# A change to a kernel

A Trainium2 kernel in Tile for eight cores. Each change is traced through the code before it is run; then its result is given, and at the end why.

## The inputs

From the reference program:

~~~python
D_MODEL = 1024
BATCH = 1
SEQ = 2048
DEPTH = 2
CHUNK = 64
HEAD_DIM = 64
ROPE_THETA = 10000.0
EPS = 1e-6
NEG_INF = -1e30
A_Q_HEADS = 8
A_KV_HEADS = 2
A_WINDOW = 128
A_WIN_CHUNKS = A_WINDOW // CHUNK
B_HEADS = 8
B_PREV_CHUNKS = 8
B_MAX_REL = 128
C_HEADS = 8
C_V_DIM = 2 * HEAD_DIM
Q_BLOCK = 128
A_Q = A_Q_HEADS * HEAD_DIM
A_KV = A_KV_HEADS * HEAD_DIM
A_W = A_Q
B_W = B_HEADS * HEAD_DIM
EVEN_IN = A_Q + 2 * A_KV + A_W + 4 * B_W
EVEN_MIX = A_W + B_W
C_QK = C_HEADS * 2 * HEAD_DIM
C_W = C_HEADS * C_V_DIM
ODD_IN = 2 * C_QK + 2 * C_W
N_EVEN = (DEPTH + 1) // 2
N_ODD = DEPTH // 2
EVEN_SIZES = (A_Q, A_KV, A_KV, A_W, B_W, B_W, B_W, B_W)
kernel_name = "chunk_causal_hybrid_swa_relbias_diffattn"
_drawn_inputs = setup_float32
def setup_float32(seed: int = 0) -> dict:
    key = jax.random.key(0)
    ks = jax.random.split(key, 24)
    f32 = jnp.float32
    def gain(k, shape):
        return jnp.ones(shape, f32) + 0.02 * jax.random.normal(k, shape, f32)
    return {
        "x": jax.random.normal(ks[0], (BATCH, SEQ, D_MODEL), f32),
        "ev_norm": gain(ks[1], (N_EVEN, D_MODEL)),
        "ev_w_in": jax.random.normal(ks[2], (N_EVEN, D_MODEL, EVEN_IN), f32) * D_MODEL ** -0.5,
        "ev_w_out": jax.random.normal(ks[3], (N_EVEN, EVEN_MIX, D_MODEL), f32) * EVEN_MIX ** -0.5,
        "ev_a_q_norm": gain(ks[4], (N_EVEN, HEAD_DIM)),
        "ev_a_k_norm": gain(ks[5], (N_EVEN, HEAD_DIM)),
        "ev_a_sinks": jax.random.normal(ks[6], (N_EVEN, A_Q_HEADS), f32),
        "ev_b_q_norm": gain(ks[7], (N_EVEN, HEAD_DIM)),
        "ev_b_k_norm": gain(ks[8], (N_EVEN, HEAD_DIM)),
        "ev_b_rel_bias": 0.5 * jax.random.normal(ks[9], (N_EVEN, B_HEADS, 2 * B_MAX_REL + 1), f32),
        "od_norm": gain(ks[10], (N_ODD, D_MODEL)),
        "od_w_in": jax.random.normal(ks[11], (N_ODD, D_MODEL, ODD_IN), f32) * D_MODEL ** -0.5,
        "od_w_out": jax.random.normal(ks[12], (N_ODD, C_W, D_MODEL), f32) * C_W ** -0.5,
        "od_q_norm": gain(ks[13], (N_ODD, HEAD_DIM)),
        "od_k_norm": gain(ks[14], (N_ODD, HEAD_DIM)),
        "od_lambda_q1": 0.1 * jax.random.normal(ks[15], (N_ODD, HEAD_DIM), f32),
        "od_lambda_k1": 0.1 * jax.random.normal(ks[16], (N_ODD, HEAD_DIM), f32),
        "od_lambda_q2": 0.1 * jax.random.normal(ks[17], (N_ODD, HEAD_DIM), f32),
        "od_lambda_k2": 0.1 * jax.random.normal(ks[18], (N_ODD, HEAD_DIM), f32),
        "od_subln": gain(ks[19], (N_ODD, C_V_DIM)),
    }
def setup_float32(seed=0):
    import zlib
    import numpy as np
    out = dict(_drawn_inputs(seed))
    spreads = {}
    factors = {'ev_norm': 8.0,
     'ev_a_q_norm': 8.0,
     'ev_a_k_norm': 8.0,
     'ev_a_sinks': 8.0,
     'ev_b_q_norm': 8.0,
     'ev_b_k_norm': 8.0,
     'ev_b_rel_bias': 2.875,
     'od_norm': 3.695,
     'od_q_norm': 7.012,
     'od_k_norm': 7.223,
     'od_lambda_q1': 2.692,
     'od_lambda_k1': 3.707,
     'od_lambda_q2': 2.876,
     'od_lambda_k2': 5.849,
     'od_subln': 8.0}
    for name, (base, spread) in spreads.items():
        noise = np.random.default_rng([zlib.crc32(name.encode()), seed]).standard_normal(out[name].shape)
        drawn = base * np.exp(spread * noise) if base else spread * noise
        out[name] = __import__('jax').numpy.asarray(drawn.astype(out[name].dtype))
    for name, factor in factors.items():
        out[name] = (out[name] * factor).astype(out[name].dtype)
    return out
def setup_inputs():
    return {k: jnp.asarray(v).astype(jnp.bfloat16) for k, v in setup_float32(0).items()}
~~~

## The kernel

This version passes the check below.

~~~python
import math
import numpy as np
import concourse.bass as bass
import concourse.tile as tile
from concourse import mybir
from concourse.masks import make_identity
F32 = mybir.dt.float32
F16 = mybir.dt.float16
BF16 = mybir.dt.bfloat16
ACT = mybir.ActivationFunctionType
ALU = mybir.AluOpType
AX = mybir.AxisListType
S, D, P, NT = 2048, 1024, 128, 16
EPS = 1e-6
BIG = 60000.0
GROUPS = [list(range(8))]
EVEN_OFF = dict(aq=0, ak=512, av=640, ag=768, bq=1280, bk=1792, bv=2304, bg=2816)
def input_shard_spec():
    eight = ("core_a", "core_b", "hbm")
    return {
        "ev_a_sinks": (None, eight),
        "ev_b_rel_bias": (None, eight, None),
    }
def _tables():
    inv = 1.0 / (10000.0 ** (np.arange(0, 64, 2, dtype=np.float32) / np.float32(64)))
    ang = np.arange(S, dtype=np.float32)[:, None] * inv[None, :].astype(np.float32)
    cos, sin = np.cos(ang).astype(np.float32), np.sin(ang).astype(np.float32)
    tok = lambda a: np.ascontiguousarray(a.reshape(NT, P, 32).transpose(1, 0, 2))
    ch = np.arange(S) // 64
    oh16 = (ch[None, :] % 16 == np.arange(16)[:, None]).astype(np.float32)
    oh32 = (ch[None, :] == np.arange(32)[:, None]).astype(np.float32)
    qa = np.zeros((16, S), np.float32)
    qb = np.zeros((32, S), np.float32)
    for t in range(NT):
        for cq in (2 * t, 2 * t + 1):
            cols = slice(cq * 64, cq * 64 + 64)
            okA = {(cq - j) % 16 for j in range(3)}
            okB = {(cq - j) % 16 for j in range(9)}
            for j in range(16):
                qa[j, cols] = 0.0 if j in okA else -BIG
                qb[j, cols] = 0.0 if j in okB else -BIG
            for c in range(2 * t - 8, 2 * t - 2):
                qb[16 + c % 16, cols] = 1.0
    qc = np.where(np.arange(32)[:, None] <= ch[None, :], 0.0, -BIG).astype(np.float32)
    auxA = np.stack([qa, oh16 * BIG], 1)
    auxB = np.stack([qb, np.concatenate([oh16 * BIG, oh16], 0)], 1)
    auxC = np.zeros((64, 2, S), np.float32)
    auxC[0, 1] = 1.0
    auxC[1:33] = np.stack([qc, oh32 * BIG], 1)
    return tok(cos), tok(sin), auxA.astype(np.float16), auxB.astype(np.float16), auxC.astype(np.float16)
def kernel(tc, ins, outs):
    nc = tc.nc
    out = outs[0]
    cos_np, sin_np, auxA_np, auxB_np, auxC_np = _tables()
    cos_d = nc.inline_tensor(cos_np, name="cos_tab")
    sin_d = nc.inline_tensor(sin_np, name="sin_tab")
    auxA_d = nc.inline_tensor(auxA_np, name="aux_a")
    auxB_d = nc.inline_tensor(auxB_np, name="aux_b")
    auxC_d = nc.inline_tensor(auxC_np, name="aux_c")
    lam_init = 0.8 - 0.6 * math.exp(-0.3)
    V, A, G, PE = nc.vector, nc.scalar, nc.gpsimd, nc.tensor
    pid = nc.partition_id()
    from contextlib import ExitStack
    with ExitStack() as es:
        es.enter_context(nc.allow_non_contiguous_dma(reason="small gathers"))
        es.enter_context(nc.allow_low_precision(reason="fp16 operands"))
        cst = es.enter_context(tc.tile_pool(name="cst", bufs=1))
        wk = es.enter_context(tc.tile_pool(name="wk", bufs=3))
        sm = es.enter_context(tc.tile_pool(name="sm", bufs=6))
        l1s = ExitStack()
        l1p = l1s.enter_context(tc.tile_pool(name="l1p", bufs=1))
        es.enter_context(tc.manual_schedule(engines={mybir.EngineType.PE, mybir.EngineType.Activation, mybir.EngineType.DVE, mybir.EngineType.Pool}))
        xo = cst.tile([P, 2, D], BF16, name="xo")
        nc.sync.dma_start(out=xo[:, 0, :], in_=ins["x"][0, bass.ds(pid * 128, 128), :])
        g1 = cst.tile([P, D], BF16, name="g1", tag="gd")
        A.dma_start(out=g1[:], in_=ins["ev_norm"][0].partition_broadcast(P))
        nc.sync.dma_start(out=xo[:, 1, :], in_=ins["x"][0, bass.ds(pid * 128 + 1024, 128), :])
        mhalf = cst.tile([P, 4], F32, name="mhalf")
        V.memset(mhalf[:], -0.5)
        warm = cst.tile([P, 1], F32, name="warm")
        A.activation(warm[:], mhalf[:, 0:1], ACT.Exp)
        QKa = l1p.tile([P, 2, S], F16, name="QKa")
        QKb = l1p.tile([P, 2, S], F16, name="QKb")
        V.memset(QKa[64:128], 0.0)
        V.memset(QKb[0:64], 0.0)
        rt2 = []
        def bload(ap1d, n, name):
            t = cst.tile([P, n], BF16, name=name)
            nc.sync.dma_start(out=t[:], in_=ap1d.partition_broadcast(P))
            return t
        gaq = bload(ins["ev_a_q_norm"][0], 64, "gaq")
        gak = bload(ins["ev_a_k_norm"][0], 64, "gak")
        gbq = bload(ins["ev_b_q_norm"][0], 64, "gbq")
        gbk = bload(ins["ev_b_k_norm"][0], 64, "gbk")
        gq2 = bload(ins["od_q_norm"][0], 64, "gq2")
        gk2 = bload(ins["od_k_norm"][0], 64, "gk2")
        cosT = cst.tile([P, NT, 32], F32, name="cosT", tag="yr0")
        sinT = cst.tile([P, NT, 32], F32, name="sinT", tag="yr1")
        nc.sync.dma_start(out=cosT[:], in_=cos_d[:])
        nc.sync.dma_start(out=sinT[:], in_=sin_d[:])
        w1 = cst.tile([P, 8, 512], BF16, name="w1")
        w1v = ins["ev_w_in"][0].rearrange("(k p) n -> p k n", p=P)
        kvh = (pid // 4) * 64
        hq = pid * 64
        secs = [("aq", hq), ("bq", hq), ("ak", kvh), ("bk", hq), ("av", kvh), ("bv", hq), ("ag", hq), ("bg", hq)]
        for j, (nm, off) in enumerate(secs):
            nc.sync.dma_start(out=w1[:, :, j * 64:(j + 1) * 64], in_=w1v[:, :, bass.ds(off + EVEN_OFF[nm], 64)])
        idb = cst.tile([P, P], BF16, name="idb")
        make_identity(nc, idb[:])
        idh = cst.tile([P, P], F16, name="idh")
        V.tensor_copy(idh[:], idb[:])
        QK2 = cst.tile([P, 2, 2, S], F16, name="QK2")
        hT = [cst.tile([P, 1024], F16, name=f"hT{h}") for h in range(2)]
        yT = [cst.tile([P, 8, 128], F16, name=f"yT{h}") for h in range(2)]
        x2 = cst.tile([P, 2, D], F32, name="x2")
        def rms_scale(dst, ssq, inv_n, eps, n):
            t = sm.tile([P, n], F32, name="rms_t", tag=f"rms{n}")
            V.tensor_scalar(t[:], ssq, inv_n, eps, ALU.mult, ALU.add)
            G.tensor_tensor(dst, t[:], mhalf[:, 0:n], ALU.pow)
        def a2a(src, dst):
            with tc.collective(replica_groups=GROUPS, shared_outs=[dst[:]], sems=1) as cc:
                (recv,) = cc.sems
                inc = cc.remote_dma_broadcast_einops(dst[:], src[:], remote_sem=recv, rearrange="R p S c -> S p R c")
                cc.wait_inc(recv, inc, acquire=[dst[:]])
        def gather(src, dst):
            with tc.collective(replica_groups=GROUPS, shared_outs=[dst[:]], sems=1) as cc:
                (recv,) = cc.sems
                inc = cc.remote_dma_broadcast_einops(dst[:], src[:], remote_sem=recv, repeat="R p f -> S p R f")
                cc.wait_inc(recv, inc, acquire=[dst[:]])
        pst = ExitStack()
        ps_ = pst.enter_context(tc.tile_pool(name="ps1", bufs=1, space=bass.MemoryType.PSUM))
        class PS:
            def tile(self, shape, dt, name=None, tag=None):
                tag = tag or name
                return ps_.tile(shape, dt, name=name, tag=tag, bufs={"pj": 2, "S": 2}.get(tag, 1))
        ps = PS()
        hn = {}
        nsq = {}
        def power(h, n):
            if n == 0:
                nsq[h] = (wk.tile([P, D], F16, name="h16", bufs=1), sm.tile([P, 2], F32, name="ss4"))
            h16, ss = nsq[h]
            c = slice(n * 512, (n + 1) * 512)
            A.activation(h16[:, c], x2[:, h, c], ACT.Square, accum_out=ss[:, n:n + 1])
        def norm_a(h):
            h16, ss = nsq[h]
            st_ = sm.tile([P, 1], F32, name="ss2")
            V.tensor_tensor(st_[:], ss[:, 0:1], ss[:, 1:2], ALU.add)
            rs = sm.tile([P, 1], F32, name="rs2")
            rms_scale(rs[:], st_[:], 1.0 / D, EPS, 1)
            hn[h] = (h16, rs)
        def norm_b(src, gain, h):
            h16, rs = hn[h]
            V.scalar_tensor_tensor(h16[:], src, rs[:], gain[:], ALU.mult, ALU.mult)
            hn[h] = h16
        def spread(h, dst, tag="pt"):
            h16 = hn[h]
            th = ps.tile([P, 8, P], F16, name="thp", tag=tag)
            for k in range(8):
                PE.transpose(th[:, k, :], h16[:, k * P:(k + 1) * P], idh[:])
            A.copy(hT[h][:], th[:].rearrange("p k c -> p (k c)"))
            gather(hT[h], dst)
        hA1 = [cst.tile([P, 8, 1024], F16, name=f"hB{h}", tag=f"xh{h}") for h in range(2)]
        rs0 = []
        for h in range(2):
            ss = sm.tile([P, 1], F32, name="ss2")
            A.activation(hT[h][:], xo[:, h, :], ACT.Square, accum_out=ss[:])
            rs0.append(sm.tile([P, 1], F32, name="rs2"))
            rms_scale(rs0[h][:], ss[:], 1.0 / D, EPS, 1)
        for h in range(2):
            h16 = wk.tile([P, D], F16, name="h16", bufs=1)
            th = ps.tile([P, 8, P], F16, name="thp", tag=("pt", "x")[h])
            for n in range(2):
                c = slice(n * 512, (n + 1) * 512)
                V.scalar_tensor_tensor(h16[:, c], xo[:, h, c], rs0[h][:], g1[:, c], ALU.mult, ALU.mult)
                for k in range(4 * n, 4 * n + 4):
                    PE.transpose(th[:, k, :], h16[:, k * P:(k + 1) * P], idh[:])
                A.copy(hT[h][:, c], th[:, 4 * n:4 * n + 4].rearrange("p k c -> p (k c)"))
            gather(hT[h], hA1[h])
            if h == 0:
                V.memset(QKa[64:65, 0, 0:1], 0.0)
                V.memset(QKb[0:1, 0, 0:1], 0.0)
        nc.sync.dma_start(out=QKa[64:80], in_=auxA_d[:])
        nc.sync.dma_start(out=QKb[0:32], in_=auxB_d[:])
        rel = ins["ev_b_rel_bias"]
        T = nc.dram_tensor("rel_ext", [1, 384], BF16)
        r1 = rel[0, 0:1, :]
        nc.sync.dma_start(out=T[0:1, 0:256], in_=r1[:, 1:257])
        nc.sync.dma_start(out=T[0, 256:383].unsqueeze(1), in_=r1[0, 256:257].partition_broadcast(127))
        biasn = l1p.tile([P, 256], BF16, name="biasn")
        hk = l1p.tile([P, 256], BF16, name="hk")
        cfb = cst.tile([P, 1], BF16, name="cfb")
        V.memset(cfb[:], 1.0)
        nc.sync.dma_start(out=cfb[16:32], in_=r1[0, 256:257].partition_broadcast(16))
        sinkb = cst.tile([P, 1], BF16, name="sinkb")
        nc.sync.dma_start(out=sinkb[:], in_=ins["ev_a_sinks"][0].partition_broadcast(P))
        nc.sync.dma_start(out=hk[:], in_=bass.AP(T[:].tensor, 0, [[1, P], [1, 256]]))
        def rope_tables(gq, gk, nm, pool):
            g = cst.tile([P, 2, 64], F32, name="gt" + nm)
            gn = cst.tile([P, 2, 64], F32, name="gn" + nm)
            V.tensor_scalar(g[:, 0, :], gq[:], 0.125, None, ALU.mult)
            V.tensor_copy(g[:, 1, :], gk[:])
            V.tensor_scalar(gn[:, :, 0:32], g[:, :, 32:64], -1.0, None, ALU.mult)
            V.tensor_copy(gn[:, :, 32:64], g[:, :, 0:32])
            c = pool.tile([P, NT, 2, 64], F32, name="C" + nm)
            s = pool.tile([P, NT, 2, 64], F32, name="Sn" + nm)
            def piece(j, n):
                tab, gg, dst = ((cosT, g, c), (sinT, gn, s))[n]
                V.tensor_tensor(
                    dst[:, :, j, :].rearrange("p t (h d) -> p t h d", h=2),
                    tab[:].unsqueeze(2).to_broadcast([P, NT, 2, 32]),
                    gg[:, j, :].rearrange("p (h d) -> p h d", h=2).unsqueeze(1).to_broadcast([P, NT, 2, 32]),
                    ALU.mult)
            return c, s, [lambda j=j, n=n: piece(j, n) for j in range(2) for n in range(2)]
        C1, S1, pieces = rope_tables(gaq, gak, "1", l1p)
        rt2.extend(rope_tables(gq2, gk2, "2", cst))
        for f in pieces + rt2[2]:
            f()
        gb = cst.tile([P, 2, 64], F32, name="gb")
        V.tensor_scalar(gb[:, 0, :], gbq[:], 0.125, None, ALU.mult)
        V.tensor_copy(gb[:, 1, :], gbk[:])
        sink = cst.tile([P, 1], F32, name="sink")
        nsk = cst.tile([P, 2], F32, name="nsk")
        def biases():
            V.tensor_scalar(QKb[0:32, 0, :], QKb[0:32, 0, :], cfb[0:32], None, ALU.mult)
            V.tensor_copy(biasn[:], hk[:, ::-1])
            V.tensor_copy(sink[:], sinkb[:])
            V.memset(nsk[:], 3.0e38)
            V.tensor_scalar(nsk[:, 0:1], sinkb[:], -1.0, None, ALU.mult)
        w2 = cst.tile([P, 8, 512], BF16, name="w2")
        wo1 = cst.tile([P, 8, D], BF16, name="wo1", tag="wo")
        g2 = cst.tile([P, D], BF16, name="g2", tag="gd")
        sub = cst.tile([P, 1], BF16, name="sub")
        subs = cst.tile([P, 1], F32, name="subs")
        nlam = cst.tile([P, 1], F32, name="nlam")
        lqs = [cst.tile([P, 64], BF16, name="l" + n) for n in ("q1", "k1", "q2", "k2")]
        def late_loads():
            for t, n in zip(lqs, ("q1", "k1", "q2", "k2")):
                nc.sync.dma_start(out=t[:], in_=ins["od_lambda_" + n][0].partition_broadcast(P))
            nc.sync.dma_start(out=sub[:], in_=ins["od_subln"][0].rearrange("(p o) -> p o", o=1))
            V.memset(wo1[:, 0, 0:1], 0.0)
            for h in range(2):
                nc.sync.dma_start(out=wo1[h * 64:h * 64 + 64],
                                  in_=ins["ev_w_out"][0, h * 512:h * 512 + 512, :].rearrange("(r p) n -> p r n", p=64))
            nc.sync.dma_start(out=g2[:], in_=ins["od_norm"][0].partition_broadcast(P))
            w2v = ins["od_w_in"][0].rearrange("(k p) n -> p k n", p=P)
            for j in range(4):
                nc.sync.dma_start(out=w2[:, :, j * 128:(j + 1) * 128], in_=w2v[:, :, bass.ds(pid * 128 + j * 1024, 128)])
            for m in range(2):
                nc.sync.dma_start(out=QK2[64 - 64 * m:128 - 64 * m, m], in_=auxC_d[:])
        lsum = cst.tile([P, 2], F32, name="lsum")
        lexp = cst.tile([P, 2], F32, name="lexp")
        ltmp = cst.tile([P, 2, 64], F32, name="ltmp")
        def lambdas(n):
            if n == 0:
                G.tensor_scalar(subs[:], sub[:], 0.5 * (1.0 - lam_init), None, ALU.mult)
                for j in range(2):
                    G.tensor_tensor(ltmp[:, j], lqs[2 * j][:], lqs[2 * j + 1][:], ALU.mult)
            elif n == 1:
                for j in range(2):
                    A.activation(ltmp[:, j], ltmp[:, j], ACT.Copy, accum_out=lsum[:, j:j + 1])
                A.activation(lexp[:], lsum[:], ACT.Exp)
            else:
                G.tensor_tensor(nlam[:], lexp[:, 1:2], lexp[:, 0:1], ALU.subtract)
                G.tensor_scalar(nlam[:], nlam[:], -lam_init, None, ALU.add)
        yr = []
        V1 = l1p.tile([P, NT, 128], F16, name="V1")
        V2 = cst.tile([P, NT, 130], F16, name="V2")
        V.memset(V2[:, :, 128:130], 1.0)
        SG = cst.tile([P, NT, 128], F16, name="SG")
        hA = [cst.tile([P, 8, 1024], F16, name=f"hA{h}", tag=f"xh{h}") for h in range(2)]
        def qk_norm(pj, eps):
            sq = wk.tile([P, 256], F32, name="sq", bufs=2)
            A.activation(sq[:], pj[:, 0:256], ACT.Square)
            ss = sm.tile([P, 4], F32, name="ss")
            V.tensor_reduce(ss[:], sq[:].rearrange("p (g d) -> p g d", g=4), AX.X, ALU.add)
            rs = sm.tile([P, 4], F32, name="rs")
            rms_scale(rs[:], ss[:], 1.0 / 64, eps, 4)
            qn = wk.tile([P, 4, 64], F32, name="qn", bufs=2)
            V.tensor_tensor(qn[:], pj[:, 0:256].rearrange("p (g d) -> p g d", g=4),
                            rs[:].unsqueeze(2).to_broadcast([P, 4, 64]), ALU.mult)
            return qn
        def put_qk(ps, qk16, dlo, dhi, t):
            tq = ps.tile([P, 2, P], F16, name="tq", tag="x")
            for j in range(2):
                PE.transpose(tq[:, j, :], qk16[:, j * 128:(j + 1) * 128], idh[:])
            c = slice(t * P, (t + 1) * P)
            V.tensor_copy(dlo[0:64, :, c], tq[0:64])
            A.copy(dhi[64:128, :, c], tq[64:128])
        st = {}
        dr = {}
        def live(t):
            return 0 <= t < NT
        def project1(t, ks):
            if not live(t):
                return
            if ks[0] == 0:
                st[t] = dict(pj=ps.tile([P, 512], F32, name="pj"))
            pj = st[t]["pj"]
            for k in ks:
                PE.matmul(pj[:], hA1[t // 8][:, t % 8, k * P:(k + 1) * P], w1[:, k, :], start=(k == 0), stop=(k == 7))
        def squares1(t):
            if not live(t):
                return
            d = st[t]
            d["sq"] = wk.tile([P, 256], F32, name="sq", bufs=2)
            A.activation(d["sq"][:], d["pj"][:, 0:256], ACT.Square)
        def gates1(t):
            if not live(t):
                return
            d = st[t]
            A.activation(V1[:, t, :], d["pj"][:, 256:384], ACT.Copy, scale=0.5)
            d["th"] = wk.tile([P, 128], F32, name="th", bufs=2)
            A.activation(d["th"][:], d["pj"][:, 384:512], ACT.Tanh, scale=0.5)
            ss = sm.tile([P, 4], F32, name="ss")
            V.tensor_reduce(ss[:], d["sq"][:].rearrange("p (g d) -> p g d", g=4), AX.X, ALU.add)
            d["rs"] = sm.tile([P, 4], F32, name="rs")
            rms_scale(d["rs"][:], ss[:], 1.0 / 64, EPS, 4)
        def swish1(t):
            if not live(t):
                return
            d = st[t]
            d["sg"] = wk.tile([P, 128], F32, name="sg", bufs=6)
            V.scalar_tensor_tensor(d["sg"][:], d["th"][:], 1.0, d["pj"][:, 384:512], ALU.add, ALU.mult)
        def rotate1(t):
            if not live(t):
                return
            d = st[t]
            qn = wk.tile([P, 4, 64], F32, name="qn", bufs=2)
            V.tensor_tensor(qn[:], d["pj"][:, 0:256].rearrange("p (g d) -> p g d", g=4),
                            d["rs"][:].unsqueeze(2).to_broadcast([P, 4, 64]), ALU.mult)
            qk16 = wk.tile([P, 2, 2, 64], F16, name="qk16")
            q4 = qn[:].rearrange("p (a b) d -> p a b d", a=2)
            G.tensor_tensor(qk16[:, :, 1, :], q4[:, :, 1, :], gb[:], ALU.mult)
            t1 = wk.tile([P, 2, 64], F32, name="t1", bufs=2)
            t2 = wk.tile([P, 2, 64], F32, name="t2", bufs=2)
            G.tensor_tensor(t1[:], q4[:, :, 0, :], C1[:, t], ALU.mult)
            for h in range(2):
                G.tensor_tensor(t2[:, :, h * 32:h * 32 + 32], q4[:, :, 0, 32 - h * 32:64 - h * 32],
                                S1[:, t, :, h * 32:h * 32 + 32], ALU.mult)
            G.tensor_tensor(qk16[:, :, 0, :], t1[:], t2[:], ALU.add)
            d["qk"] = qk16
        def turn1(t):
            if live(t):
                put_qk(ps, st[t]["qk"][:].rearrange("p a b d -> p (a b d)"), QKa, QKb, t)
        def geom1(t):
            n0 = max(0, t - 1)
            nn = (t + 1 - n0) * P
            f0 = max(0, t - 4)
            nf = max(0, (t - 1 - f0)) * P
            return n0, nn, f0, nf, 256 - nn, 512 - nn, 512 + nf
        def score1(t):
            if not live(t):
                return
            n0, nn, f0, nf, a0, b0, b1 = geom1(t)
            Sx = ps.tile([P, 1024], F32, name="Sx", tag="S")
            q = slice(t * P, (t + 1) * P)
            PE.matmul(Sx[:, a0:256], QKa[:, 0, q], QKa[:, 1, n0 * P:(t + 1) * P], start=True, stop=True)
            PE.matmul(Sx[:, b0:512], QKb[:, 0, q], QKb[:, 1, n0 * P:(t + 1) * P], start=True, stop=False)
            PE.matmul(Sx[:, b0:512], idb[:], biasn[:, 256 - nn:256], start=False, stop=True)
            if nf:
                PE.matmul(Sx[:, 512:b1], QKb[:, 0, q], QKb[:, 1, f0 * P:f0 * P + nf], start=True, stop=True)
            st[t]["S"] = Sx
        def peaks1(t):
            if not live(t):
                return
            n0, nn, f0, nf, a0, b0, b1 = geom1(t)
            Sx = st[t]["S"]
            nm = sm.tile([P, 2], F32, name="nm")
            V.tensor_reduce(nm[:, 0:1], Sx[:, a0:256], AX.X, ALU.max, negate=True)
            V.tensor_reduce(nm[:, 1:2], Sx[:, b0:b1], AX.X, ALU.max, negate=True)
            V.tensor_tensor(nm[:], nm[:], nsk[:], ALU.min)
            st[t]["nm"] = nm
        def exps1(t):
            if not live(t):
                return
            n0, nn, f0, nf, a0, b0, b1 = geom1(t)
            d = st[t]
            Sx, nm = d["S"], d["nm"]
            d["p"] = p = wk.tile([P, 1024], F16, name="p1", bufs=2)
            d["l"] = l = sm.tile([P, 2], F32, name="l")
            d["es"] = es = sm.tile([P, 1], F32, name="es")
            A.activation(p[:, a0:256], Sx[:, a0:256], ACT.Exp, bias=nm[:, 0:1], accum_out=l[:, 0:1])
            A.activation(p[:, b0:b1], Sx[:, b0:b1], ACT.Exp, bias=nm[:, 1:2], accum_out=l[:, 1:2])
            A.activation(es[:], sink[:], ACT.Exp, bias=nm[:, 0:1])
        def sums1(t):
            if not live(t):
                return
            d = st[t]
            V.tensor_tensor(d["l"][:, 0:1], d["l"][:, 0:1], d["es"][:], ALU.add)
            d["r"] = sm.tile([P, 2], F32, name="r")
            V.reciprocal(d["r"][:], d["l"][:])
        def flip1(t):
            if not live(t):
                return
            n0, nn, f0, nf, a0, b0, b1 = geom1(t)
            d = st[t]
            cols = [a0 + i * P for i in range(nn // P)] + [b0 + i * P for i in range(nn // P)] + [512 + i * P for i in range(nf // P)]
            d["pt"] = ps.tile([P, 8, P], F16, name="pt")
            for i, c in enumerate(cols):
                PE.transpose(d["pt"][:, i, :], d["p"][:, c:c + P], idh[:])
        def land1(t):
            if not live(t) or "pts" in st[t]:
                return
            n0, nn, f0, nf, a0, b0, b1 = geom1(t)
            n = 2 * (nn // P) + nf // P
            d = st[t]
            d["pts"] = wk.tile([P, 8, P], F16, name="pts", bufs=2)
            if t < 11:
                A.copy(d["pts"][:, 0:n, :], d["pt"][:, 0:n, :])
            else:
                V.tensor_copy(d["pts"][:, 0:3, :], d["pt"][:, 0:3, :])
                A.copy(d["pts"][:, 3:n, :], d["pt"][:, 3:n, :])
        def mix1(t):
            if not live(t):
                return
            n0, nn, f0, nf, a0, b0, b1 = geom1(t)
            d = st[t]
            kts = [n0 + i for i in range(nn // P)] * 2 + [f0 + i for i in range(nf // P)]
            na, n = nn // P, len(kts)
            o = ps.tile([P, 128], F32, name="o", tag="x")
            for i in range(n):
                lo = 0 if i < na else 64
                PE.matmul(o[:, lo:lo + 64], d["pts"][:, i, :], V1[:, kts[i], lo:lo + 64],
                          start=(i == 0 or i == na), stop=(i == na - 1 or i == n - 1))
            d["y"] = y = wk.tile([P, 128], F16, name="y1")
            for j in range(2):
                c = slice(j * 64, j * 64 + 64)
                V.scalar_tensor_tensor(y[:, c], o[:, c], d["r"][:, j:j + 1], d["sg"][:, c], ALU.mult, ALU.mult)
        def tail1(t):
            if not live(t):
                return
            y = st.pop(t)["y"]
            ty = ps.tile([P, P], F16, name="ty", tag="x")
            PE.transpose(ty[:], y[:], idh[:])
            dr[t] = ty
        def drop1(t):
            if live(t):
                (A.copy if t < 11 else V.tensor_copy)(yT[t // 8][:, t % 8, :], dr.pop(t)[:])
        pos = {}
        def out1(h, n, tag):
            pos[h, n] = po = ps.tile([P, 512], F32, name="po", tag=tag)
            c = slice(n * 512, (n + 1) * 512)
            for k in range(8):
                PE.matmul(po[:], yr[h][:, k, :], wo1[:, k, c], start=(k == 0), stop=(k == 7))
        def add1(h, n):
            c = slice(n * 512, (n + 1) * 512)
            V.tensor_tensor(x2[:, h, c], pos.pop((h, n))[:], xo[:, h, c], ALU.add)
        def project2(t, ks):
            if not live(t):
                return
            if ks[0] == 0:
                st[t] = dict(pj=ps.tile([P, 512], F32, name="pj", tag=("pj", "pj", "pt")[t % 3] if t < 8 else "S"))
            pj = st[t]["pj"]
            for k in ks:
                PE.matmul(pj[:], hA[t // 8][:, t % 8, k * P:(k + 1) * P], w2[:, k, :], start=(k == 0), stop=(k == 7))
        def gates2(t):
            if not live(t):
                return
            d = st[t]
            sq = wk.tile([P, 256], F32, name="sq", bufs=2)
            A.activation(sq[:], d["pj"][:, 0:256], ACT.Square)
            A.copy(V2[:, t, 0:128], d["pj"][:, 256:384])
            th = wk.tile([P, 128], F32, name="th", bufs=2)
            A.activation(th[:], d["pj"][:, 384:512], ACT.Tanh, scale=0.5)
            ss = sm.tile([P, 4], F32, name="ss")
            V.tensor_reduce(ss[:], sq[:].rearrange("p (g d) -> p g d", g=4), AX.X, ALU.add)
            d["rs"] = sm.tile([P, 4], F32, name="rs")
            rms_scale(d["rs"][:], ss[:], 1.0 / 64, EPS, 4)
            V.scalar_tensor_tensor(SG[:, t, :], th[:], 1.0, d["pj"][:, 384:512], ALU.add, ALU.mult)
        def rotate2(t):
            if t not in st or "qk" in st[t]:
                return
            C2, S2, _ = rt2
            d = st[t]
            qn = wk.tile([P, 4, 64], F32, name="qn", bufs=2)
            V.tensor_tensor(qn[:], d["pj"][:, 0:256].rearrange("p (g d) -> p g d", g=4),
                            d["rs"][:].unsqueeze(2).to_broadcast([P, 4, 64]), ALU.mult)
            q4 = qn[:].rearrange("p (a b) d -> p a b d", a=2)
            t1 = wk.tile([P, 2, 2, 64], F16, name="u1", bufs=3)
            t2 = wk.tile([P, 2, 2, 64], F16, name="u2", bufs=3)
            bc = lambda a, n: a.unsqueeze(2).to_broadcast([P, 2, 2, n])
            for hh, E in ((0, G), (1, V)):
                E.tensor_tensor(t2[:, :, :, hh * 32:hh * 32 + 32], q4[:, :, :, 32 - hh * 32:64 - hh * 32],
                                bc(S2[:, t, :, hh * 32:hh * 32 + 32], 32), ALU.mult)
            V.tensor_tensor(t1[:], q4, bc(C2[:, t], 64), ALU.mult)
            d["qk"] = (t1, t2)
        def turn2(t):
            if t not in st or "qk" not in st[t]:
                return
            qk16 = st.pop(t)["qk"]
            turned.add(t)
            tq = ps.tile([P, 2, P], F32, name="tq", tag="x" if t < 5 else "pj")
            for j in range(2):
                for n in range(2):
                    PE.matmul(tq[:, j, :], qk16[n][:, j].rearrange("p b d -> p (b d)"), idh[:], start=(n == 0), stop=(n == 1))
            c = slice(t * P, (t + 1) * P)
            for m in range(2):
                A.copy(QK2[m * 64:m * 64 + 64, m, :, c], tq[m * 64:m * 64 + 64])
        def regain(h, n, tag):
            out1(h, n, tag)
            add1(h, n)
        def step1(s):
            drop1(s - 6)
            land1(s - 5)
            gates1(s - 1)
            project1(s, (0, 1, 2))
            if s == 13:
                yr.extend(cst.tile([P, 8, 128], F16, name=f"yr{h}", tag=f"yr{h}") for h in range(2))
                a2a(yT[0], yr[0])
            sums1(s - 5)
            turn1(s - 2)
            swish1(s - 1)
            exps1(s - 4)
            if s == 16:
                norm_b(x2[:, 0, :], g2, 0)
            project1(s, (3, 4))
            score1(s - 3)
            rotate1(s - 1)
            mix1(s - 5)
            peaks1(s - 3)
            if s in (14, 15):
                regain(0, s - 14, "S")
            if s == 16:
                spread(0, hA[0])
            project1(s, (5, 6, 7))
            squares1(s)
            flip1(s - 4)
            tail1(s - 5)
            if s == 1:
                biases()
                late_loads()
            if 4 <= s <= 6:
                lambdas(s - 4)
            if s in (14, 15):
                power(0, s - 14)
            if s == 15:
                norm_a(0)
        turned = set()
        def step2(s_, between=None):
            project2(s_, (0, 1, 2, 3, 4, 5, 6))
            turn2(s_ - (3 if s_ < 8 else 2))
            project2(s_, (7,))
            gates2(s_)
            if s_ < 8:
                rotate2(s_ - 1)
            if between:
                between()
            if s_ >= 8:
                rotate2(s_)
        for s_ in range(NT + 5):
            step1(s_)
        drop1(NT - 1)
        a2a(yT[1], yr[1])
        pst.close()
        l1s.close()
        ps2_ = es.enter_context(tc.tile_pool(name="ps2", bufs=1, space=bass.MemoryType.PSUM, reuse_waits="tile"))
        class PS2:
            def tile(self, shape, dt, name=None, tag=None):
                tag = tag or name
                return ps2_.tile(shape, dt, name=name, tag=tag, bufs={"S": 4, "pj": 2}.get(tag, 1))
        ps = PS2()
        for s_ in range(3):
            step2(s_)
        for n in range(2):
            regain(1, n, "S")
            power(1, n)
        norm_a(1)
        wo2 = cst.tile([P, 8, D], BF16, name="wo2", tag="wo")
        nc.sync.dma_start(out=wo2[:], in_=ins["od_w_out"][0].rearrange("(r p) n -> p r n", p=P))
        l2p = es.enter_context(tc.tile_pool(name="l2p", bufs=1, reuse_waits="tile"))
        wc = es.enter_context(tc.tile_pool(name="wc", bufs=2, reuse_waits="tile"))
        yT2 = [l2p.tile([P, 8, 128], F16, name=f"zT{h}") for h in range(2)]
        yr2 = [l2p.tile([P, 8, 128], F16, name=f"zr{h}") for h in range(2)]
        fin = [l2p.tile([P, D], BF16, name=f"fin{h}") for h in range(2)]
        s2 = {}
        def unit_list(i):
            return [(i, k0, min(i + 1, k0 + 4)) for k0 in range(0, i + 1, 4)]
        def score2(i, k0):
            d = s2.setdefault(i, {})
            k1 = min(i + 1, k0 + 4)
            w, wo = (k1 - k0) * P, (min(k1, i) - k0) * P
            n = i // 4 + 1
            q = slice(i * P, (i + 1) * P)
            if k0 == 0:
                d["nm16"] = sm.tile([P, 2], F16, name="nm16")
                if n > 1:
                    d["nm"] = sm.tile([P, 2, 4], F32, name="nm2")
            Sx = [ps.tile([P, 512], F32, name="Sa", tag="S") for m in range(2)]
            if wo:
                for m in range(2):
                    r = slice(m * 64, m * 64 + 64)
                    PE.matmul(Sx[m][:, 0:wo], QK2[r, m, 0, q], QK2[r, m, 1, k0 * P:k0 * P + wo], start=True, stop=True)
            if w > wo:
                for m in range(2):
                    PE.matmul(Sx[m][:, wo:w], QK2[:, m, 0, q], QK2[:, m, 1, q], start=True, stop=True)
            for m in range(2):
                dst = d["nm"][:, m, k0 // 4:k0 // 4 + 1] if n > 1 else d["nm16"][:, m:m + 1]
                V.tensor_reduce(dst, Sx[m][:, 0:w], AX.X, ALU.max, negate=True)
            if k1 == i + 1 and n > 1:
                V.tensor_reduce(d["nm16"][:], d["nm"][:, :, 0:n], AX.X, ALU.min)
        def seat2(i):
            d = s2[i]
            row = ps.tile([P, 2, P], F32, name="row", tag="S")
            for m in range(2):
                PE.matmul(row[0:1, m, :], d["nm16"][:, m:m + 1], idh[:], start=True, stop=True)
            for m in range(2):
                r = 64 - 64 * m
                A.copy(QK2[r:r + 1, m, 0, i * P:(i + 1) * P], row[0:1, m])
            d["seated"] = True
        def flip2(u, m):
            i, k0, k1 = u
            q = slice(i * P, (i + 1) * P)
            St = ps.tile([P, 4, P], F32, name="St", tag="pj")
            for k in range(k0, k1):
                PE.matmul(St[:, k - k0, :], QK2[:, m, 1, k * P:(k + 1) * P], QK2[:, m, 0, q], start=True, stop=True)
            pm = wc.tile([P, 4, P], F16, name="pm", bufs=6)
            A.activation(pm[:, 0:k1 - k0], St[:, 0:k1 - k0], ACT.Exp)
            return pm
        def mix2(u, m, pm):
            i, k0, k1 = u
            d = s2[i]
            if "o" not in d:
                d["o"] = ps.tile([P, 260], F32, name="o", tag=("x", "pt")[rank[i] % 2])
            for k in range(k0, k1):
                PE.matmul(d["o"][:, m * 130:m * 130 + 129], pm[:, k - k0, :], V2[:, k, 0:129],
                          start=(k == 0 and m == 0), stop=(k == i and m == 1))
        def blend2(i):
            d = s2[i]
            o = d["o"]
            w = sm.tile([P, 4], F32, name="w2s")
            A.activation(w[:, 0:1], o[:, 128:129], ACT.Copy, scale=nlam[:])
            A.copy(w[:, 1:2], o[:, 258:259])
            A.activation(w[:, 2:3], o[:, 128:129], ACT.Copy, scale=math.sqrt(EPS))
            t2 = wc.tile([P, 128], F32, name="t2b", bufs=2)
            A.activation(t2[:], o[:, 130:258], ACT.Copy, scale=w[:, 0:1])
            A.activation(w[:, 3:4], w[:, 2:3], ACT.Square, scale=w[:, 1:2])
            d["w"], d["t2"] = w, t2
        def join2(i):
            d = s2[i]
            d["oc"] = oc = wc.tile([P, 128], F32, name="oc", bufs=3)
            V.scalar_tensor_tensor(oc[:], d["o"][:, 0:128], d["w"][:, 1:2], d["t2"][:], ALU.mult, ALU.add)
            d["ep"] = d["w"][:, 3:4]
        def scale2(i):
            d = s2[i]
            jk = wc.tile([P, 128], F32, name="jk", bufs=1)
            ss = sm.tile([P, 1], F32, name="sso")
            A.activation(jk[:], d["oc"][:], ACT.Square, accum_out=ss[:])
            d["og"] = og = wc.tile([P, 128], F32, name="og", bufs=2)
            G.tensor_tensor(og[:], d["oc"][:], SG[:, i, :], ALU.mult)
            t = sm.tile([P, 1], F32, name="rst")
            G.tensor_scalar(t[:], ss[:], 1.0 / 128, d["ep"], ALU.mult, ALU.add)
            rs = sm.tile([P, 1], F32, name="rso")
            G.tensor_tensor(rs[:], t[:], mhalf[:, 0:1], ALU.pow)
            d["f"] = rs
        def shape2(i):
            d = s2[i]
            d["y"] = y = wc.tile([P, 128], F16, name="y2", bufs=6)
            G.tensor_scalar(y[:], d["og"][:], d["f"][:], None, ALU.mult)
        def tail2(grp):
            ty = ps.tile([P, 4, P], F16, name="ty2", tag="pj")
            for n, i in enumerate(grp):
                PE.transpose(ty[:, n, :], s2.pop(i)["y"][:], idh[:])
            s2["ty", grp] = ty
        def drop2(grp):
            i = grp[0]
            A.activation(yT2[i // 8][:, i % 8:i % 8 + len(grp), :], s2.pop(("ty", grp))[:, 0:len(grp)], ACT.Copy, scale=subs[:])
        fa = [cst.tile([P, 2, 8, 512], BF16, name=f"fa{h}", tag=f"xh{h}") for h in range(2)]
        po2 = {}
        def out2(h, n, ks):
            c = slice(n * 512, (n + 1) * 512)
            if ks[0] == 0:
                po2[h, n] = ps.tile([P, 512], F32, name="po2", tag="S")
            po = po2[h, n]
            for k in ks:
                PE.matmul(po[:], yr2[h][:, k, :], wo2[:, k, c], start=(k == 0), stop=(k == 7))
            if ks[-1] == 7:
                V.tensor_tensor(fin[h][:, c], po[:], x2[:, h, c], ALU.add)
        def deliver(h, n):
            c = slice(n * 512, (n + 1) * 512)
            gather(fin[h][:, c], fa[h][:, n])
            ov = out[0, h * 1024:(h + 1) * 1024, c].rearrange("(r p) d -> p r d", p=P)
            nc.sync.dma_start(out=ov, in_=fa[h][:, n])
        order = list(range(NT))
        rank = {i: n for n, i in enumerate(order)}
        clans = [(0, 1, 2, 3), (4, 5, 6, 7), (8, 9, 10, 11), (12, 13, 14), (15,)]
        units = [u for i in order for u in unit_list(i)]
        NU = len(units)
        AHEAD = 6
        plan = {}
        def at_tick(j, kind, f, *a):
            plan.setdefault((j, kind), []).append((f, a))
        def fire(j, kind):
            for f, a in plan.pop((j, kind), []):
                f(*a)
        LO, HI = (0, 1, 2, 3), (4, 5, 6, 7)
        def arrive(j, grp):
            drop2(grp)
            if 7 in grp:
                a2a(yT2[0], yr2[0])
                for n in range(2):
                    at_tick(j + 4 + 3 * n, "pe", out2, 0, n, LO)
                    at_tick(j + 5 + 3 * n, "pe", out2, 0, n, HI)
                    at_tick(j + 6 + 3 * n, "pe", deliver, 0, n)
            if grp == clans[-1]:
                a2a(yT2[1], yr2[1])
                for n in range(2):
                    out2(1, n, LO + HI)
                    deliver(1, n)
        todo, wait = [], []
        for n, (i, k0, k1) in enumerate(units):
            todo.append((score2, i, k0))
            todo.extend((seat2, t) for t in wait)
            wait = [i] if k1 == i + 1 else []
        todo.extend((seat2, t) for t in wait)
        asked = 0
        def ask(n):
            nonlocal asked
            while todo:
                f, *a = todo[0]
                if n == 0 or (f is score2 and a[0] not in turned):
                    return
                if f is score2:
                    n -= 1
                    asked += 1
                todo.pop(0)
                f(*a)
        step2(3, lambda: ask(1))
        norm_b(x2[:, 1, :], g2, 1)
        step2(4, lambda: ask(1))
        spread(1, hA[1], "S")
        for s_ in range(5, 8):
            step2(s_, lambda: ask(1))
        START = 3
        j, held, t, nxt = 0, None, 0, 8
        while j < NU or held or plan:
            now, u = [], None
            fire(t, "join")
            if j < NU and s2.get(units[j][0], {}).get("seated"):
                u = units[j]
                j += 1
            for m in range(2):
                if u:
                    now.append(flip2(u, m))
                if held:
                    mix2(held[0], m, held[1][m])
            fire(t, "pe")
            fire(t, "act")
            if START <= t and nxt < NT:
                step2(nxt, lambda: ask(1))
                nxt += 1
            else:
                if t < 3:
                    rotate2(7)
                    turn2(5 + t)
                if nxt in (NT, NT + 1):
                    turn2(nxt - 2)
                    nxt += 1
                ask(2 if asked - j < 8 else 1)
            fire(t, "dve")
            if held and held[0][2] == held[0][0] + 1:
                i = held[0][0]
                at_tick(t + 1, "join", blend2, i)
                at_tick(t + 1, "join", join2, i)
                at_tick(t + 2, "act", scale2, i)
                at_tick(t + 2, "dve", shape2, i)
                for grp in clans:
                    if i == max(grp, key=lambda t: rank[t]):
                        at_tick(t + 4, "pe", tail2, grp)
                        at_tick(t + 4, "act", arrive, t + 4, grp)
            held = (u, now) if u else None
            t += 1
~~~

## The check

Each version is built for the chip and then run in the instruction-level simulator with its race detector on. The run must end, and the outputs must be finite and agree with the reference within bounds. A version can fail by a data race, a semaphore race, a deadlock, NaN or inf, wrong values, a read of memory that it has not written, or a refusal by the build. The simulator fills memory that was never written with NaN and refuses most reads of bytes that still belong to an earlier tile. Tile gives a tile its slot at its first write; tiles of one tag take their slots in the order in which the code first writes them, while other ready work may be reordered; a deadlock over slots is found when the kernel is built.

## Change 1, to the kernel above

~~~diff
--- before.py
+++ after.py
@@ -151,14 +151,17 @@
             hn[h] = (h16, rs)
         def norm_b(src, gain, h):
             h16, rs = hn[h]
-            V.scalar_tensor_tensor(h16[:], src, rs[:], gain[:], ALU.mult, ALU.mult)
+            for n in range(2):
+                c = slice(n * 512, (n + 1) * 512)
+                V.scalar_tensor_tensor(h16[:, c], src[:, c], rs[:], gain[:, c], ALU.mult, ALU.mult)
             hn[h] = h16
         def spread(h, dst, tag="pt"):
             h16 = hn[h]
             th = ps.tile([P, 8, P], F16, name="thp", tag=tag)
-            for k in range(8):
-                PE.transpose(th[:, k, :], h16[:, k * P:(k + 1) * P], idh[:])
-            A.copy(hT[h][:], th[:].rearrange("p k c -> p (k c)"))
+            for n in range(2):
+                for k in range(4 * n, 4 * n + 4):
+                    PE.transpose(th[:, k, :], h16[:, k * P:(k + 1) * P], idh[:])
+                A.copy(hT[h][:, n * 512:(n + 1) * 512], th[:, 4 * n:4 * n + 4].rearrange("p k c -> p (k c)"))
             gather(hT[h], dst)
         hA1 = [cst.tile([P, 8, 1024], F16, name=f"hB{h}", tag=f"xh{h}") for h in range(2)]
         rs0 = []
@@ -406,11 +409,7 @@
             n = 2 * (nn // P) + nf // P
             d = st[t]
             d["pts"] = wk.tile([P, 8, P], F16, name="pts", bufs=2)
-            if t < 11:
-                A.copy(d["pts"][:, 0:n, :], d["pt"][:, 0:n, :])
-            else:
-                V.tensor_copy(d["pts"][:, 0:3, :], d["pt"][:, 0:3, :])
-                A.copy(d["pts"][:, 3:n, :], d["pt"][:, 3:n, :])
+            A.copy(d["pts"][:, 0:n, :], d["pt"][:, 0:n, :])
         def mix1(t):
             if not live(t):
                 return
@@ -501,8 +500,9 @@
             out1(h, n, tag)
             add1(h, n)
         def step1(s):
-            drop1(s - 6)
-            land1(s - 5)
+            if s < NT:
+                drop1(s - 6)
+                land1(s - 5)
             gates1(s - 1)
             project1(s, (0, 1, 2))
             if s == 13:
@@ -512,16 +512,22 @@
             turn1(s - 2)
             swish1(s - 1)
             exps1(s - 4)
-            if s == 16:
+            if s >= NT:
+                drop1(s - 6)
+                land1(s - 5)
+            if s == 15:
                 norm_b(x2[:, 0, :], g2, 0)
             project1(s, (3, 4))
             score1(s - 3)
             rotate1(s - 1)
             mix1(s - 5)
             peaks1(s - 3)
-            if s in (14, 15):
-                regain(0, s - 14, "S")
-            if s == 16:
+            if s == 14:
+                for n in range(2):
+                    regain(0, n, ("S", "x")[n])
+                    power(0, n)
+                norm_a(0)
+            if s == 15:
                 spread(0, hA[0])
             project1(s, (5, 6, 7))
             squares1(s)
@@ -532,10 +538,6 @@
                 late_loads()
             if 4 <= s <= 6:
                 lambdas(s - 4)
-            if s in (14, 15):
-                power(0, s - 14)
-            if s == 15:
-                norm_a(0)
         turned = set()
         def step2(s_, between=None):
             project2(s_, (0, 1, 2, 3, 4, 5, 6))
~~~

### Trace

1. Hunks in order.
 - `norm_b`: one V instruction over 1024 columns becomes two of 512 (`h16`, `x2`, `gain`).
 - `spread`: the eight transposes and one A copy become two groups of four transposes, each followed by an A copy. It touches `thp` on the given tag and `hT[h]`.
 - `land1`: the V/A split for t >= 11 becomes one A copy into `pts`.
 - `step1` head: `drop1(s - 6)` and `land1(s - 5)` now run first only for s < NT (16). For s >= 16 they run after `exps1(s - 4)`, hence after `turn1(s - 2)`. PSUM tags `x` and `pt` are touched.
 - `norm_b(0)` moves from s = 16 to 15; both `regain`s, both `power`s and `norm_a(0)` move to s = 14, the second `regain` on tag `x`; `spread(0)` moves from 16 to 15.
 - The old `power`/`norm_a` lines at the tail of `step1` are removed.

2. `norm_b`: `src` is `x2[:, 0, :]` or `x2[:, 1, :]`, [P, 1024], so `src[:, c]` with c = 0:512 and 512:1024 covers it. `rs` is a [P, 1] scalar as before. `h16` was written by `power` with A Square as scratch, and both `power` calls come before `norm_b` in each path: s = 14 against s = 15 for h = 0, and before `step2(3)` for h = 1. It closes.

3. `spread`: k runs 0..3 then 4..7, and `th[:, 4*n:4*n+4]` flattens to 512 columns of `hT[h]`. `th` is [P, 8, P] F16, 2048 bytes, one bank. Do the second group's PE writes meet the A copy of the first group in one bank? Under Tile, same-bank accesses by two engines within a tensor are serialised, so the second group waits for the first copy. The copy waits only on the first group, so no cycle arises. It closes.

4. `land1`: for a middle tile t = 12, nn = 256 and nf = 384, so n = 2*2 + 3 = 7 blocks. The single A copy moves 0:7, the same blocks that 0:3 and 3:7 covered. A may read PSUM and write F16 to SBUF. It closes.

5. s = 14, the early `regain`. `yr[0]` is filled by `a2a(yT[0], yr[0])` at s = 13, after `drop1(7)` at the head of that step, so all eight blocks of `yT[0]` are written. `out1(0, 0, "S")` takes a slot of `S` (2 slots). The two holders are Sx(10) and Sx(11). Sx(10) is read by `peaks1(10)` at s = 13 and `exps1(10)` at s = 14, both earlier than this point. It closes.

6. `out1(0, 1, "x")`: `x` has one slot by `bufs={"pj": 2, "S": 2}.get(tag, 1)`. Its holder at that point is `o` from `mix1(9)`, whose V readers are already issued in `mix1`. `po` is [P, 512] F32, one bank, and `add1` is its only reader, issued at once. `tail1(9)` then takes the slot afterwards. It closes.

7. `power(0, 0)` reads x2 columns 0:512, written by the preceding `add1(0, 0)`; `power(0, 1)` follows `add1(0, 1)`. `norm_a(0)` follows both. The `ss4`, `h16` names are set by n = 0. It closes.

8. `spread(0)` at s = 15 uses tag `pt` (one slot). The holder is pt(10), flipped at s = 14 and landed by `land1(10)` at the head of s = 15, since 15 < NT. `flip1(11)` comes after `spread`, and the copies out of `thp` are issued inside `spread`. `hA[0]` shares tag `xh0` with `hA1[0]`, whose last reader is `project1(7)` at s = 7. It closes.

9. `step1` head for s >= 16, first trip. At the end of s = 15, `tail1(10)` writes `ty` for t = 10 into tag `x`, and `dr[10] = ty`. Its only reader is `drop1(10)`, called with s - 6 = 10 at s = 16.
 At s = 16 the order is now `gates1(15)`, `project1(16)` (nothing), `sums1(11)`, `turn1(14)`, `swish1(15)`, `exps1(12)`, then `drop1(10)`, `land1(11)`.
 Is `turn1(14)` live, and does it take `x`? `live(14)` holds as 14 < 16, and `put_qk` runs `tq = ps.tile([P, 2, P], F16, name="tq", tag="x")`. So tq(14) is the next tile of the one-slot tag, and its first write, the PE transpose, needs ty(10) released.

10. Who releases ty(10)? `drop1(10)` has t = 10 < 11, so it is `A.copy(yT[1][:, 2, :], ty)`. On the A queue, `put_qk` earlier issues `A.copy(dhi[64:128, :, c], tq[64:128])`, which reads tq(14).
 Could A take the drop first? `tc.manual_schedule` names PE, Activation, DVE and Pool, so those engines keep code order, and the Trainium skill gives the ScalarE queue as strict FIFO.
 The cycle is: PE transpose into tq(14) waits for ty(10)'s slot; ty(10) is freed by the A copy in `drop1(10)`; that copy stands behind A's copy out of tq(14); that copy waits for the PE transpose. `exps1(12)` on A also stands before the drop but adds no need to the cycle.

11. Does another slot relieve it? PSUM holds pj 2 + S 2*2 + pt 1 + x 1 = 8 banks, and `x` stays at one slot. The `o` of `mix1(10)` is an earlier holder and does not help. The passing order had `drop1(10)` ahead of `turn1(14)` on A, which made ty(10) free first. The cycle stands for every schedule that keeps code order per engine.

12. s = 17 repeats it: `turn1(15)` against ty(11), whose drop is now on V, with `V.tensor_copy(dlo...)` of tq(15) ahead of it on V. From s = 18 `turn1` is not live, so `drop1` there meets only `mix1`, which follows it. `land1(11)` after `exps1(12)` at s = 16 is harmless: `pt` gets its next write in `flip1(12)`, later.

13. Weighing: the split copies, the early `regain` and `spread` all close on the order of their readers. The one certain fault is the slot cycle at s = 16 on tag `x` among PE and A, independent of data and timing. It should appear as a deadlock over slots when the kernel is built, before any value is computed.

Verdict before the run: it deadlocks (chance of passing: 3 in 100).

### Result

The version deadlocked.

~~~text
concourse.bass_interp.DeadlockException: Deadlock detected!
Tile wo2_1719 (needed by I-1720, InstDMACopy from kernel.py::572) is waiting for a slot of tag 'wo' of pool 'cst' (bufs=1); all of that tag's slots are held by wo1_264.
Tile tq_1405 (needed by I-1406, InstMatmult from kernel.py::289) is waiting for a slot of tag 'x' of pool 'ps1' (bufs=1); all of that tag's slots are held by ty_1391.
If the tiles on a line above must be live at the same time, raise bufs= for their tag or give some of them another tag.
Core 0, ins I-1407, InstMatmult from kernel.py::289 deadlocked waiting for instruction I-1406, InstMatmult from kernel.py::289 to start in instruction I-1407
Core 0, ins I-1408, InstTensorCopy from kernel.py::291 deadlocked waiting for instruction I-1406, InstMatmult from kernel.py::289 to complete in instruction I-1408
Core 0, ins I-1408, InstTensorCopy from kernel.py::291 deadlocked waiting for instruction I-1407, InstMatmult from kernel.py::289 to complete in instruction I-1408
Core 0, ins I-1409, InstTensorCopy from kernel.py::292 deadlocked waiting for instruction I-1406, InstMatmult from kernel.py::289 to complete in instruction I-1409
Core 0, ins I-1409, InstTensorCopy from kernel.py::292 deadlocked waiting for instruction I-1408, InstTensorCopy from kernel.py::291 to complete in instruction I-1409
Core 0, ins I-1409, InstTensorCopy from kernel.py::292 deadlocked waiting for instruction I-1407, InstMatmult from kernel.py::289 to complete in instruction I-1409
Core 0, ins I-1411, InstTensorScalarPtr from kernel.py::327 deadlocked waiting for instruction I-1408, InstTensorCopy from kernel.py::291 to start in instruction I-1411
Core 0, ins I-1415, InstActivation from kernel.py::386 deadlocked waiting for instruction I-1409, InstTensorCopy from kernel.py::292 to start in instruction I-1415
Core 0, ins I-1416, InstActivation from kernel.py::387 deadlocked waiting for instruction I-1415, InstActivation from kernel.py::386 to start in instruction I-1416
[cut]
~~~

## Trying a fix

Steps 9 and 10 of the trace found this cycle: tq_1405, needed by I-1406, waits for the 'x' slot held by ty_1391, whose drop follows I-1409 on A. Step 12 names its twin at s = 17. Drops must precede live turns; wo2_1719 likely waits only downstream.

~~~diff
--- before.py
+++ after.py
@@ -501,6 +501,7 @@
             add1(h, n)
         def step1(s):
+            if s < NT + 2:
+                drop1(s - 6)
             if s < NT:
-                drop1(s - 6)
                 land1(s - 5)
             gates1(s - 1)
@@ -513,6 +514,7 @@
             swish1(s - 1)
             exps1(s - 4)
+            if s >= NT + 2:
+                drop1(s - 6)
             if s >= NT:
-                drop1(s - 6)
                 land1(s - 5)
             if s == 15:
~~~

At s = 16 and 17 the drops of ty(10) and ty(11) now precede the copies out of tq(14) and tq(15), so the 'x' slot is free in time. From s = 18 no turn is live, and the late drop still precedes mix1. The late land1 uses 'pt' alone, before mix1 and flip1. No tile or bank is added. The early regain and spread were never reached by a run and carry the remaining risk, which looks small. Chance of passing: 92 in 100.

The patched version passed the check.

The pass confirms that `drop1` at the head at s = 16 and 17 cures the slot cycle for the check; neither trip was run alone, nor was the patched version run on a chip. The patch gives up the late drop on those two trips only. The late `land1` from s = 16 and the late drop from s = 18 stay. In the forecast, "were never reached by a run" holds for the simulator; PE's code order puts both before I-1406, where the build stopped.

## Why change 1 failed

The rule is from the code: tag `x` has one slot, and `manual_schedule` keeps PE, Activation, DVE and Pool in code order, so the copy that frees a tile cannot stand behind a reader of the next tile of that tag. Before the change, `drop1` at the head of every step freed `ty` before `turn1` asked for the slot.

On a chip. The build stops while the instructions are being ordered, so no program exists and nothing reaches a chip.

The trace in hindsight. Steps 9 and 10 decided it, with the right pair and the right cycle. Step 1 is false in "both `regain`s, both `power`s and `norm_a(0)` move to s = 14": `regain(0, 0)` and `power(0, 0)` already ran at s = 14; `regain(0, 1)`, `power(0, 1)` and `norm_a(0)` moved there from 15. Step 12 is false in "`drop1` there meets only `mix1`": at s = 18 `tail1(13)` also takes `x`, likewise after the drop, so the finding holds. Step 13 is false in "The one certain fault": the cycle at s = 17 follows from the code order just as surely. The second cycle of step 12, at s = 17 with ty(11) on V, is not shown by a run of its own; the patched version removes it by the same move. The pass settles the early `regain` on `x`, `spread` at s = 15, the split copies, the late `land1` and the late drop from s = 18 for this check.

To carry over. When an instruction that frees a tile of a single-slot tag is moved later, list every tile of that tag first written in between, and check whether a writer or reader of that new tile, or anything that waits for one, stands ahead of the moved instruction on an engine kept in code order.
